# A change to a kernel

A Trainium2 kernel in raw Bass. Each change is traced through the code before it is run; then its result is given, and at the end why.

## The inputs

From the reference program:

~~~python
D_MODEL = 1024
BATCH = 1
SEQ = 512
DEPTH = 2
N_MIXERS = 2
N_A_LAYERS = (DEPTH + 1) // 2
N_B_LAYERS = DEPTH // 2
ATT_HEADS = 16
ATT_KV_HEADS = 4
HEAD_DIM = D_MODEL // ATT_HEADS
GROUP = ATT_HEADS // ATT_KV_HEADS
IDX_HEADS = 8
IDX_DIM = 64
TOPK_MAX = 256
Q_BLOCK = 128
ROPE_THETA = 10000.0
Q_COLS = ATT_HEADS * HEAD_DIM
KV_COLS = ATT_KV_HEADS * HEAD_DIM
IQ_COLS = IDX_HEADS * IDX_DIM
IK_COLS = IDX_DIM
IW_COLS = IDX_HEADS
IN_COLS = Q_COLS + 2 * KV_COLS + IQ_COLS + IK_COLS + IW_COLS
RWKV_HEAD = 64
RWKV_HEADS = D_MODEL // RWKV_HEAD
DECAY_LORA = 64
ICL_LORA = 64
GATE_LORA = 160
LNX_EPS = 64e-5
D_FF = 4 * D_MODEL
NORM_EPS = 1e-6
DEPTH_2 = 1
MIX_WIDTH = D_MODEL
CONV_WIDTH = MIX_WIDTH // 2
CONV_GROUPS = 8
CONV_K = 3
MLSTM_HEADS = 4
MLSTM_V_DIM = (MIX_WIDTH - CONV_WIDTH) // MLSTM_HEADS
MLSTM_QK_DIM = MLSTM_V_DIM // 2
CHUNK = 128
D_FF_2 = 2816
FFN_RESIDUAL_SCALE = 0.5
EPS = 1e-6
NEG_INF = -1e30
W_IN_COLS = sum(IN_SIZES)
def setup_inputs(seed=0):
    out = dict(first_inputs(seed))
    for name, value in second_inputs(seed + 1).items():
        if name != "x":
            out[name + "_2"] = value
    return out
def setup_inputs(seed=0):
    import zlib
    import numpy as np
    out = dict(_drawn_inputs(seed))
    spreads = {}
    factors = {'rwkv_w1': 6.418,
     'rwkv_w2': 6.699,
     'rwkv_lnx_w': 4.32,
     'rwkv_lnx_b': 3.651,
     'conv_b_2': 4.972,
     'gate_i_bias_2': 8.0,
     'mlstm_norm_2': 3.249,
     'norm_ffn2_post_2': 3.633}
    for name, (base, spread) in spreads.items():
        noise = np.random.default_rng([zlib.crc32(name.encode()), seed]).standard_normal(out[name].shape)
        drawn = base * np.exp(spread * noise) if base else spread * noise
        out[name] = __import__('jax').numpy.asarray(drawn.astype(out[name].dtype))
    for name, factor in factors.items():
        out[name] = (out[name] * factor).astype(out[name].dtype)
    return out
~~~

## The kernel

This version passes the check below. Parts that the changes do not touch are left out, as marked.

~~~python
import numpy as np
from contextlib import ExitStack
from itertools import chain
import concourse.bass as bass
from concourse import mybir
from concourse.alu_op_type import AluOpType as ALU
F32 = mybir.dt.float32
F32R = mybir.dt.float32r
I32 = mybir.dt.int32
ACT = mybir.ActivationFunctionType
AX = mybir.AxisListType
P = 128
T = 512
D = 1024
KT = D // P
NB = T // P
HD = 64
# ... lines 18 to 22 left out
BASE = 1 << SEED
TOPK = min(256, T // 4)
D_FF, D_FF2 = 4 * D, 2816
Q_COLS, KV_COLS, IQ_COLS, IK_COLS, IW_COLS = 1024, 256, 512, 64, 8
# ... lines 27 to 89 left out
    def tick(self, *events):
        self.n += self.step
        for e in events:
            assert e not in self.value, e
            self.value[e] = self.n
        return self.sem, self.step
    def at(self, event):
        return self.sem, self.value[event] if event in self.value else self.told[event] if self.told else 1
    def now(self):
        return self.sem, self.n
# ... lines 100 to 102 left out
    def take(self, use, keep=False):
        self.turn = (self.turn + 1) % 8
        while self.turn in self.kept:
            self.turn = (self.turn + 1) % 8
        if keep:
            self.kept.add(self.turn)
        self.holder[use] = self.turn
        return self.turn
    def give(self, use):
        self.kept.discard(self.holder[use])
# ... lines 113 to 125 left out
        self.mix_loaded = new("mix_consts_loaded", 16)
# ... lines 127 to 135 left out
        self.h_hi = new("h_hi_written")
        self.squared = new("squared")
        self.root = new("root_taken")
# ... lines 139 to 145 left out
        self.h_lo = new("h_lo_written")
        self.ssq = new("ssq_added")
        self.rstd = new("rstd_ready")
        self.diag = new("rstd_diagonal")
        self.rb = new("rstd_row_kept")
        self.vector_step = new("vector_step")
# ... lines 152 to 169 left out
        self.bias = new("bias_ready")
# ... lines 171 to 173 left out
        self.recip = new("sums_inverted")
# ... lines 175 to 179 left out
        self.v_kept = new("v_kept")
# ... lines 181 to 184 left out
        self.f_out = new("ffn_out_kept")
        self.normed = new("post_normed")
        self.rw_h = new("rwkv_h")
        self.mixed = new("mixed_with_shift")
# ... lines 189 to 216 left out
        self.gate = new("gate_kept")
        self.mix_kept = new("mixer_kept")
        self.gate_act = new("gate_rows_activated")
        self.row_turned = new("rows_turned")
        self.row = new("rows_ready")
        self.sig = new("o_gated")
        self.mx_scored = new("mixer_scored")
        self.mx_score = new("mixer_scores_kept")
        self.picked = new("row_picked")
        self.mx_arg = new("exponent_argument")
        self.mx_exp = new("exponential")
        self.mx_masked = new("exponential_masked")
        self.weight = new("weighted")
        self.mx_sum = new("values_summed")
        self.num = new("numerator_kept")
        self.head = new("head_ready")
# ... lines 233 to 238 left out
        self.bank = Banks([self.ctx.enter_context(nc.psum_tensor(f"bank{i}", [P, T], F32)) for i in range(8)])
# ... lines 240 to 243 left out
        self.stat = self.sb("stat", [P, 6, NB])
# ... lines 245 to 249 left out
        self.scratch = [self.sb(f"scratch{i}", [P, T]) for i in range(6)]
        self.squares = self.scratch[0:4]
# ... lines 252 to 262 left out
    def sb(self, name, shape, dt=F32, ctx=None, **kw):
        return (ctx or self.ctx).enter_context(self.nc.sbuf_tensor(name, shape, dt, **kw))
    def constants(self, group, ctx=None, **kw):
        t = self.sb(f"const_{group}", [P, sum(_CONST[n].shape[1] for n in GROUPS[group])], F32, ctx, **kw)
        at = 0
# ... lines 268 to 272 left out
    def c(self, name, rows=P):
        return self.consts[name][0:rows, :]
    def vec(self, name, j):
        return self.vecs[:, VAT[name] + j:VAT[name] + j + 1]
# ... lines 277 to 280 left out
        self.Hh = self.sb(f"h_hi{n}", [P, KT, T], F32R, self.op_ctx)
        self.Hl = self.sb(f"h_lo{n}", [P, KT, T], F32R, self.op_ctx)
# ... lines 283 to 360 left out
        for n, (rows, at, nk, cols, width, src) in enumerate(parts):
# ... lines 362 to 374 left out
        name, _, cut = k.pieces[i]
# ... lines 376 to 395 left out
        name, _, cut = k.pieces[i]
# ... lines 397 to 418 left out
def take(k, use, signal, event, keep=False):
    b = k.bank.take(use, keep)
    if b in k.bank.free:
        freed_by, freed_at = k.bank.free[b]
        k.pe.wait_ge(*freed_by.at(freed_at))
    k.bank.frees(use, signal, event)
    return k.bank[use]
# ... lines 426 to 437 left out
def linear_tensor(k, stage, name, kt_all, groups, xh, xl, x_signal, x_event, freed_by, after_strip=None, after_piece=None):
    pe, s, strips, n_pieces = k.pe, k.s, 0, 0
    for cg in range(groups):
        outs = [take(k, (stage, 4 * cg + o), *freed_by(4 * cg + o), keep=True) for o in range(4)]
        for k0 in range(0, kt_all, 4):
            nk = min(4, kt_all - k0)
            i, wh, wl = take_weights(k, name)
            for o in range(4):
                for kt in range(k0, k0 + nk):
                    if o == 0 and cg == 0:
                        pe.wait_ge(*x_signal.at(x_event(kt)))
                    w = slice((kt - k0) * 512 + o * P, (kt - k0) * 512 + o * P + P)
                    mm = mm3(pe, outs[o][:, :], wh[:, w], wl[:, w], xh[:, kt, :], xl[:, kt, :], kt == 0, kt == kt_all - 1)
                events = [(stage, 4 * cg + o)] if k0 + nk == kt_all else []
                if o == 3:
                    events += [("piece", i), (stage, "x", cg, k0)]
                if events:
                    mm.then_inc(*s.linear.tick(*events))
                if k0 + nk == kt_all:
                    k.bank.give((stage, 4 * cg + o))
                if after_strip:
                    after_strip(strips)
                strips += 1
            if after_piece:
                after_piece(n_pieces)
            n_pieces += 1
# ... lines 464 to 507 left out
        scale = k.vec("final_norm", j) if g else 1.0
# ... lines 509 to 515 left out
def add_square(k, engine, adder, stage, j, gained=False):
# ... lines 517 to 549 left out
    k.dve.tensor_tensor(k.diag[:, :, :], k.c("ident").unsqueeze(1).to_broadcast([P, NB, P]),
                        k.stat[:, row, :].unsqueeze(2).to_broadcast([P, NB, P]),
                        ALU.mult).then_inc(*k.s.diag.tick(stage))
# ... lines 553 to 559 left out
    k.dve.tensor_copy(k.rb, k.bank[stage, "rstd"][:, :]).then_inc(*k.s.rb.tick(stage))
# ... lines 561 to 579 left out
    ident = k.c("ident")
# ... lines 581 to 635 left out
    sb = lambda n, sh, dt=F32: k.sb(n, sh, dt, ctx)
    k.rope_t = sb("rope", [P, 2 * T])
    k.Q, k.K, k.V = sb("q_t", [P, KT, T]), sb("k_t", [P, 2, T]), sb("v", [P, NB, KV_COLS])
# ... lines 639 to 683 left out
def index_step_tensor(k, step):
# ... lines 685 to 687 left out
    p0 = HD * (h % 2)
# ... lines 689 to 734 left out
UNITS = [(q, b) for q in range(KT) for b in range(NB)]
RECIP, TURNED, SUMMED = 1, 3, 4
def attention_tensor(k):
    pe, s, N = k.pe, k.s, len(UNITS)
    sums = [take(k, ("o", q), s.h_lo, ("wo", q), keep=True) for q in range(2)]
    for n in range(N + SUMMED):
        if n < N:
# ... lines 742 to 744 left out
            for u in range(2):
                out = take(k, ("logits", n, u), s.shifted, (n, u))
                rows = slice(HD * u, HD * u + HD)
# ... lines 748 to 776 left out
def attention_vector(k):
    dve, s, N = k.dve, k.s, len(UNITS)
# ... lines 779 to 807 left out
def attention_scalar(k):
    act, s, N = k.act, k.s, len(UNITS)
    for n in range(N + SUMMED):
        if n < N:
            w = WIDTH[UNITS[n][1]]
            for u in range(2):
# ... lines 814 to 817 left out
                act.activation(p, p, ACT.Exp, bias=k.small[:, n % 8, 0, u:u + 1], scale=-1.0,
                               accum_out=k.small[:, n % 8, 1, u:u + 1]).then_inc(*s.exp.tick((n, u)))
# ... lines 820 to 840 left out
def dsa_tensor(k):
# ... lines 842 to 844 left out
    for kt in range(KT):
        pe.wait_ge(*s.h_lo.at(("dsa", kt)))
        w = slice(kt * 136, kt * 136 + P)
        mm = mm3(pe, out[:, :], wh[:, w], wl[:, w], k.Hh[:, kt, :], k.Hl[:, kt, :], kt == 0, kt == KT - 1)
# ... lines 849 to 851 left out
    for kt in range(KT):
        w = slice(kt * 136 + IW_COLS, kt * 136 + IW_COLS + P)
        mm = mm3(pe, out[:, :], wh[:, w], wl[:, w], k.Hh[:, kt, :], k.Hl[:, kt, :], kt == 0, kt == KT - 1)
# ... lines 855 to 860 left out
        mm = pe.transpose(out[:, 32 * t:32 * t + 32], k.rel[0][quad, t * P:t * P + P], k.c("ident")[quad, quad])
# ... lines 862 to 873 left out
    for g in range(2):
        outs = [take(k, ("dsa", ("q", 4 * g + o)), s.rope_raw, ("q", 4 * g + o), keep=True) for o in range(4)]
# ... lines 876 to 896 left out
    for k0 in range(0, KT, 4):
# ... lines 898 to 904 left out
        for t in range(NB):
            for kt in range(k0, k0 + 4):
                w, ts = slice((kt - k0) * 512 + KV_COLS, (kt - k0) * 512 + 512), slice(t * P, t * P + P)
# ... lines 908 to 919 left out
def dsa_scalar(k):
# ... lines 921 to 945 left out
    for t in range(NB):
# ... lines 947 to 949 left out
        act.activation(k.V[:, t, :], k.bank["dsa", "v", t][:, 0:KV_COLS], ACT.Copy,
                       scale=k.stat[:, 0, t:t + 1]).then_inc(*s.v_kept.tick(("dsa", t)))
# ... lines 952 to 1008 left out
    name, at = GAIN[stage]
# ... lines 1010 to 1018 left out
def out_proj_vector(k, stage, then, o, before=None):
# ... lines 1020 to 1029 left out
def mlp_tensor(k, l):
    s, stage = k.s, f"mlp{l}"
    def rstd(n):
# ... lines 1033 to 1041 left out
def mlp_vector(k, l, then):
    dve, s, stage = k.dve, k.s, f"mlp{l}"
    def rstd(n):
# ... lines 1045 to 1065 left out
def mlp_scalar(k, l, then):
    act, s, stage = k.act, k.s, f"mlp{l}"
    def root(n):
        if n == 0:
            root_scalar(k, stage)
# ... lines 1071 to 1088 left out
    k.Y = k.sb(f"f_out{tag}", [P, KT, T], F32, ctx)
def gate_of(o):
    return o // 4 * 2 + o % 2, o % 4 // 2
def ffn_tensor(k, tag):
    s, stage = k.s, f"ffn{tag}"
    def rstd(n):
# ... lines 1095 to 1109 left out
        linear_tensor(k, ("f_out", tag, g), "ffn_out", nu, 2, k.Fh, k.Fl, s.u_lo, lambda kt: (tag, g, kt),
                      lambda o: (s.f_out, (tag, g, o)))
    post_norm_tensor(k, "post" + tag)
def ffn_vector(k, tag, x_event, then):
    dve, s, stage = k.dve, k.s, f"ffn{tag}"
    def rstd(n):
# ... lines 1116 to 1157 left out
def ffn_scalar(k, tag, then):
    act, s, stage = k.act, k.s, f"ffn{tag}"
    def root(n):
        if n == 0 and tag == "1":
            final_norm_scalar(k)
        elif n == 0:
            root_scalar(k, stage)
# ... lines 1165 to 1186 left out
def final_norm_vector(k, n):
    dve, s, st = k.dve, k.s, k.stat
    if n == 1:
        sums = k.bank["ffn1", "ssq"][:, 0:2 * NB].rearrange("p (r t) -> p r t", r=2)
# ... lines 1191 to 1197 left out
        dve.tensor_tensor(st[:, 3, :], st[:, 2, :], st[:, 0, :], ALU.mult).then_inc(*s.rstd.tick("both"))
# ... lines 1199 to 1222 left out
        dve.scalar_tensor_tensor(out=r[:, :], in0=k.Y[:, j, :], scalar=k.vec(name, j), in1=k.bank[stage, "rstd"][:, :],
                                 op0=ALU.mult, op1=ALU.mult).then_inc(*s.normed.tick((stage, j)))
# ... lines 1225 to 1250 left out
def mixed(k, mix):
# ... lines 1252 to 1254 left out
    k.R, k.K, k.V = sbr("rw_r", [P, KT, T]), sbr("rw_k", [P, KT, T]), sbr("rw_v", [P, NB, D])
# ... lines 1256 to 1273 left out
    for c, at in ((W_, 0), (A_, HD)):
# ... lines 1275 to 1323 left out
def rwkv_tensor(k):
# ... lines 1325 to 1328 left out
    for g in range(2):
        outs = [take(k, ("rwkv_v", g, t), s.v_kept, ("rwkv", g, t), keep=True) for t in range(NB)]
        for k0 in range(0, KT, 4):
            i, wh, wl = take_weights(k, "v")
            for kt in range(k0, k0 + 4):
# ... lines 1334 to 1336 left out
                for t in range(NB):
                    ts = slice(t * P, t * P + P)
# ... lines 1339 to 1391 left out
def rwkv_scalar(k, mlp_stage):
# ... lines 1393 to 1414 left out
    def keep(stage, name, dst):
        def evacuate(o):
            act.wait_ge(*s.linear.at((stage, o)))
            act.activation(dst[:, o, :], k.bank[stage, o][:, :], ACT.Copy).then_inc(*s.r_kept.tick((name, o)))
            if name == "k":
# ... lines 1420 to 1422 left out
                act.activation(k.scratch[o % 6][:, :], k.K[:, o, :], ACT.Square,
                               scale=k.vec("rwkv_k_k", o)).then_inc(*s.k_sq.tick(o))
# ... lines 1425 to 1447 left out
    for _ in range(4):
        cut_lo(k, min(k.turn("pool", "k") + 1, last))
def core_memory(k, ctx):
    sb = lambda n, sh: k.sb(n, sh, F32, ctx)
# ... lines 1452 to 1481 left out
    for _, n in sorted(((i + 0.5) / steps, n) for n, (_, steps) in enumerate(parts) for i in range(steps)):
        next(parts[n][0], None)
    for part, _ in parts:
        for _ in part:
# ... lines 1486 to 1500 left out
def core_tensor(k):
# ... lines 1502 to 1504 left out
    def head(j):
# ... lines 1506 to 1511 left out
        for _ in range(8):
# ... lines 1513 to 1532 left out
    def gram(j, n):
        left, right, _ = grams(k, j)[n]
        outs = [take(k, ("gram", j, u, n), s.masked, (j, u, n)) for u in range(2)]
        for t in range(NB):
            for u in range(2):
                hs, ts = slice(HD * u, HD * u + HD), slice(t * P, t * P + P)
# ... lines 1539 to 1558 left out
    def invert(j):
        LT, IX, XT = k.LT[j % 2], k.IX[j % 2], k.XT[j % 3]
        for lv in range(SEED, LEVELS + 1):
            for u in range(2):
# ... lines 1563 to 1566 left out
                if lv < LEVELS:
                    out = take(k, ("lx", j, lv, u), s.mx, (j, lv, u))
                    for t in range(NB):
                        ts = slice(t * P, t * P + P)
# ... lines 1571 to 1648 left out
        k.g2_piece, _, _ = take_weights(k, "g2")
# ... lines 1650 to 1652 left out
    mm = pe.matmul(out[:, :], g2[0:32, D + j * P:D + j * P + P], k.SG[0:32, 1, :], start=False, stop=True)
# ... lines 1654 to 1658 left out
def core_vector(k):
# ... lines 1660 to 1665 left out
        at = VAT[name]
# ... lines 1667 to 1672 left out
    def head(j):
        bt, end, mid = k.BT[j % 2], k.PE_[j % 4], k.PM[j % 4]
        K, R = k.K[:, j, :], k.R[:, j, :]
# ... lines 1676 to 1727 left out
        dve.tensor_tensor(k.KD[j % 2], K, DC, ALU.mult).then_inc(*s.prep.tick(("kt", j)))
# ... lines 1729 to 1796 left out
        for _ in range(2 * (KT - 1)):
# ... lines 1798 to 1801 left out
def core_scalar(k):
# ... lines 1803 to 1809 left out
    def head(j):
# ... lines 1811 to 1830 left out
        act.activation(DC, DC, ACT.Exp, scale=-1.0).then_inc(*s.exps.tick(("e2", j)))
        for _ in range(11):
# ... lines 1833 to 1842 left out
        for _ in range(7):
# ... lines 1844 to 1891 left out
def invert_blocks(k, j):
# ... lines 1893 to 1901 left out
    for r in range(1, BASE - 1):
        rows, right = slice(0, r), slice(r + 1, BASE)
# ... lines 1904 to 1911 left out
def core_sync(k):
    sp, s = k.sp, k.s
    N = 2 * NB
    def diagonal(name, b):
        rows = k.io[name][b * BASE:(b + 1) * BASE, :]
        return rows.rearrange("r (n c) -> n r c", n=N)[:, :, b * BASE:(b + 1) * BASE]
    def blocks(ap, b):
        return ap[b * N:(b + 1) * N, :].rearrange("n (r c) -> n r c", c=BASE)
# ... lines 1920 to 1951 left out
def rwkv_out_vector(k):
    dve, s = k.dve, k.s
    def lower(j):
        dve.wait_ge(*s.h_hi.at(("rwkv_wo", j)))
        dve.tensor_tensor(k.Hl[:, j, :], k.scratch[j % 6][:, :], k.Hh[:, j, :], ALU.subtract).then_inc(*s.h_lo.tick(("rwkv_wo", j)))
    for j in range(KT):
# ... lines 1958 to 1967 left out
        dve.tensor_tensor(by_chunk(o), by_chunk(o), k.V[:, :, j * P:(j + 1) * P], ALU.mult).then_inc(*s.mixed.tick(("gated", j)))
        if j:
            lower(j - 1)
    lower(KT - 1)
    dve.wait_ge(*s.x_back.at("x"))
    linear_vector(k, KT, 2, lambda o: out_proj_vector(k, "rwkv_wo", "mlp1", o))
def rwkv_out_scalar(k):
# ... lines 1975 to 1977 left out
    for j in range(KT):
        act.wait_ge(*s.mixed.at(("gated", j)))
        act.activation(k.Hh[:, j, :], k.scratch[j % 6][:, :], ACT.Copy).then_inc(*s.h_hi.tick(("rwkv_wo", j)))
    linear_scalar(k, "rwkv_wo", KT, 2, lambda o: out_proj_scalar(k, "rwkv_wo", "mlp1", o))
def rwkv_out_gpsimd(k):
    k.turn("pool", "g2")
    cut_lo(k, k.place["pool"] + 1)
# ... lines 1985 to 2010 stand in the diff
    pe, s = k.pe, k.s
    for _ in range(5):
        yield
    out = take(k, "mx_ct", s.row, "ct")
    pe.wait_ge(*s.row.at("stabiliser"))
# ... lines 2016 to 2021 stand in the diff
    act.wait_ge(*s.row.at("forget"))
    act.activation(k.e[:, :], k.lf[:, :], ACT.Abs).then_inc(*s.gate_act.tick("abs"))
    act.wait_ge(*s.gate_act.at("abs"))
    act.activation(k.e[:, :], k.e[:, :], ACT.Exp, scale=-1.0).then_inc(*s.gate_act.tick("exp_abs"))
    act.wait_ge(*s.row.at("one_more"))
    act.activation(k.l[:, :], k.u[:, :], ACT.Ln).then_inc(*s.gate_act.tick("ln"))
# ... lines 2028 to 2031 left out
    act.wait_ge(*s.row.at("stabiliser"))
    act.activation(k.en[:, :], k.dz[:, :], ACT.Exp, scale=-1.0).then_inc(*s.gate_act.tick("en"))
def gate_rows_vector(k):
    dve, s = k.dve, k.s
    e, u, l, dz, cn, lf, nm = (b[:, :] for b in (k.e, k.u, k.l, k.dz, k.cn, k.lf, k.nm))
    dve.wait_ge(*s.gate_act.at("gates"))
# ... lines 2038 to 2062 left out
    dve.scalar_tensor_tensor(out=lf, in0=lf, scalar=0.0, in1=l, op0=ALU.min, op1=ALU.subtract).then_inc(*s.row.tick())
    dve.wait_ge(*s.row.now())
    dve.tensor_tensor_scan(u, k.ones_r[:, :], lf, 0.0, ALU.mult, ALU.add).then_inc(*s.row.tick())
    yield
    dve.wait_ge(*s.row.now())
    dve.tensor_tensor(cn, cn, u, ALU.subtract).then_inc(*s.row.tick())
    dve.wait_ge(*s.row.now())
    dve.tensor_tensor_scan(l, cn, cn, -3.0e38, ALU.max, ALU.max).then_inc(*s.row.tick())
    dve.wait_ge(*s.row.now())
    dve.tensor_tensor(u, u, l, ALU.add).then_inc(*s.row.tick())
    yield
    dve.tensor_copy(k.e[:, :], cn).then_inc(*s.row.tick())
    dve.wait_ge(*s.row.now())
    dve.tensor_copy(k.e[BWD, :], k.cn[BWD, ::-1]).then_inc(*s.row.tick())
    dve.tensor_scalar(k.nm[FWD, :], k.l[FWD, :], -1.0, None, ALU.mult).then_inc(*s.row.tick())
    dve.tensor_scalar(k.nm[BWD, :], k.l[BWD, ::-1], -1.0, None, ALU.mult).then_inc(*s.row.tick())
# ... lines 2079 to 2085 stand in the diff
    i, wh, wl = take_weights(k, "gates")
    for kt in range(KT):
        pe.wait_ge(*s.h_lo.at(("mix", kt)))
        w = slice(kt * P, kt * P + P)
        mm = mm3(pe, out[:, :], wh[:, w], wl[:, w], k.Hh[:, kt, :], k.Hl[:, kt, :], kt == 0, kt == KT - 1)
    mm.then_inc(*s.linear.tick("gates", ("piece", i)))
    rstd_sum_tensor(k, "mix", s.ssq_pool)
    rstd_spread_tensor(k, "mix", s.rb, "mix")
    steps = gate_rows_tensor(k)
    step = lambda n: next(steps, None)
    from_h = lambda kt: ("mix", kt)
    linear_tensor(k, "mq", "mq", KT, 1, k.Hh, k.Hl, s.h_lo, from_h, lambda o: (s.mix_kept, ("mq", o)), None, step)
    outs = [take(k, ("mv", t), s.v_kept, ("mix", t), keep=True) for t in range(NB)]
    for k0 in range(0, KT, 4):
        i, wh, wl = take_weights(k, "mv")
        for kt in range(k0, k0 + 4):
            w = slice((kt - k0) * T, (kt - k0) * T + T)
            for t in range(NB):
                ts = slice(t * P, t * P + P)
                mm = mm3(pe, outs[t][:, :], k.Hh[:, kt, ts], k.Hl[:, kt, ts], wh[:, w], wl[:, w], kt == 0, kt == KT - 1)
        mm.then_inc(*s.linear.tick(("piece", i), *(["mv"] if k0 else [])))
        step(k0)
    for t in range(NB):
        k.bank.give(("mv", t))
# ... lines 2110 to 2170 stand in the diff
    act.dma_start(k.const_mix[:, :], k.io["const_mix"]).then_inc(*s.mix_loaded.tick("mix"))
    cut_hi(k, k.turn("act", "gates") + 1)
    root_scalar(k, "mix")
    act.wait_ge(*s.mix_kept.at("gates"))
    act.activation(k.GT[:, :], k.GT[:, :], ACT.Identity, bias=k.vec("gates", 0)).then_inc(*s.gate_act.tick("gates"))
    steps = gate_rows_scalar(k)
    step = lambda n: next(steps, None)
    linear_scalar(k, "mq", KT, 1, None, step)
    for k0 in range(0, KT, 4):
        cut_hi(k, k.turn("act", "mv") + 1)
        step(k0)
    for t in range(NB):
# ... lines 2183 to 2189 stand in the diff
    for name in ("cg", "hc", "bg", "mo"):
        linear_scalar(k, name, KT, 1, gate if name == "mo" else None, step)
    for o in range(4):
        act.wait_ge(*s.mix_kept.at(("bg", o)))
        act.wait_ge(*s.linear.at(x_used("mo", 1, o)))
        act.activation(k.Hh[:, o, :], k.U[:, o, 1:T + 1], ACT.Copy).then_inc(*s.h_hi.tick(("mixed", o)))
    mlstm_scalar(k)
# ... lines 2197 to 2237 stand in the diff
    dve.wait_ge(*s.rb.at("mix"))
    dve.tensor_tensor(k.GT[:, :], k.bank["gates"][:, :], k.rb, ALU.mult).then_inc(*s.mix_kept.tick("gates"))
    steps = gate_rows_vector(k)
    step = lambda n: next(steps, None)
    def q_out(o):
        dve.wait_ge(*s.linear.at(("mq", o)))
        dve.tensor_tensor(k.QK[:, o, :], k.bank["mq", o][:, :], k.rb, ALU.mult).then_inc(*s.mix_kept.tick(("mq", o)))
    def cg_out(o):
        dve.wait_ge(*s.linear.at(("cg", o)))
        dve.tensor_tensor(k.U[:, o, 1:T + 1], k.bank["cg", o][:, :], k.rb, ALU.mult).then_inc(*s.mix_kept.tick(("cg", o)))
    def hc_out(o):
        u = k.U[:, o, 1:T + 1]
        dve.wait_ge(*s.mix_kept.at(("cg", o)))
        dve.tensor_tensor(u, u, k.rb, ALU.mult).then_inc(*s.vector_step.tick())
        dve.wait_ge(*s.linear.at(("hc", o)))
# ... lines 2253 to 2259 stand in the diff
                          ALU.add).then_inc(*s.vector_step.tick())
        for tap in (1, 2):
            dve.wait_ge(*s.vector_step.now())
            dve.scalar_tensor_tensor(out=y, in0=k.U[:, o, tap:tap + T], scalar=k.vec("conv_w_2", 4 * tap + o), in1=y, op0=ALU.mult,
                                     op1=ALU.add).then_inc(*s.vector_step.tick())
        dve.wait_ge(*s.vector_step.now())
        dve.tensor_tensor(y, y, k.rb, ALU.mult).then_inc(*s.vector_step.tick())
        dve.wait_ge(*s.vector_step.now())
        dve.wait_ge(*s.linear.at(("bg", o)))
        dve.tensor_tensor(k.U[:, o, 1:T + 1], y, k.bank["bg", o][:, :], ALU.mult).then_inc(*s.mix_kept.tick(("bg", o)))
    def o_out(o):
        dve.wait_ge(*s.linear.at(("mo", o)))
        dve.tensor_tensor(k.OS[:, o, :], k.bank["mo", o][:, :], k.rb, ALU.mult).then_inc(*s.mix_kept.tick(("mo", o)))
    def y_out(o):
        if o == 0:
            dve.wait_ge(*s.h_lo.at(("mixed", KT - 1)))
        dve.wait_ge(*s.linear.at(("mix_out", o)))
        dve.tensor_copy(k.Y[:, o, :], k.bank["mix_out", o][:, :]).then_inc(*s.f_out.tick(("mix", o)))
# ... lines 2278 to 2282 left out
        linear_vector(k, KT, 1, out, None, step)
    for o in range(4):
        dve.wait_ge(*s.h_hi.at(("mixed", o)))
        dve.tensor_tensor(k.Hl[:, o, :], k.U[:, o, 1:T + 1], k.Hh[:, o, :], ALU.subtract).then_inc(*s.h_lo.tick(("mixed", o)))
    mlstm_vector(k)
# ... lines 2288 to 2338 stand in the diff
    linear_gpsimd(k, "mq", KT, 1)
    linear_gpsimd(k, "mv", KT, 1)
# ... lines 2341 to 2350 stand in the diff
    v0 = [p[0] for p in k.pieces].index("v")
    with k.ctx:
        with ExitStack() as ctx:
            k.xin, k.vecs_in = k.sb("x_in", [P, NB, D], F32, ctx), k.sb("vecs_in", [P, 2, P], F32, ctx)
            load_x_tensor(k)
# ... lines 2356 to 2423 left out
def host_arrays(inputs):
    rows = []
# ... lines 2426 to 2441 left out
def program(nc, arrays, told=None):
    io = {}
    for name, a in arrays.items():
        io[name] = nc.dram_tensor(f"in_{name}", a.shape, F32, kind="ExternalInput").ap()
    io["x_kept"] = nc.dram_tensor("x_kept", [P, KT, T], F32).ap()
    for name in ("triangles", "inverses", "inverses_t"):
        io[name] = nc.dram_tensor(name, [P, 2 * T], F32).ap()
    io["out"] = nc.dram_tensor("out", _OUT, F32, kind="ExternalOutput").ap()
# ... lines 2450 to 2461 left out
~~~

## The check

Each version is built for the chip and then run in the instruction-level simulator with its race detector on. The run must end, and the outputs must be finite and agree with the reference within bounds. A version can fail by a data race, a semaphore race, a deadlock, NaN or inf, wrong values, a read of memory that it has not written, or a refusal by the build. The simulator fills memory that was never written with NaN and refuses most reads of bytes that still belong to an earlier tile. The race detector takes semaphore waits and drains, with what follows from them, as order. Queue order serves between TensorE's matmuls and transposes, except in the row-tile case below; on another engine it does not order a compute instruction's write after an earlier compute instruction's read, whatever the distance. It also counts as data races, when nothing orders them, two engines on one PSUM bank and 32-partition quadrant, reads included; two matmuls from different row tiles of one tiling mode into one bank and quadrant; and two Pool instructions in which different Q7 cores both read or both write the same 16 partitions, the cores being counted from each operand's start partition. A wait on an engine's compute instruction covers its earlier compute instructions. Most reads of SBUF or PSUM bytes last written under another tensor's name are refused, padding included.

## Change 1, to the kernel above

~~~diff
--- before.py
+++ after.py
@@ -1985,26 +1985,39 @@
     linear_gpsimd(k, "rwkv_wo", KT, 2)
 NH, DK = 4, 64
 FWD, BWD = slice(0, 32), slice(32, 64)
-MX_ITEMS = [(h, d, n, si) for h in range(NH) for d in range(2)
-            for n, si in enumerate(range(NB) if d == 0 else range(NB - 1, -1, -1))]
-MX_AHEAD = 3
+MX_GROUPS = [(h, d) for h in range(NH) for d in range(2)]
+NG = len(MX_GROUPS)
+VW = P + 2
 def mixer_memory(k, ctx):
     sb = lambda n, sh: k.sb(n, sh, F32, ctx)
     k.const_mix = k.constants("mix", ctx)
-    k.QK, k.V, k.OS = sb("mx_qk", [P, 4, T]), sb("mx_v", [P, NB, T]), sb("mx_o", [P, 4, T])
+    k.QK, k.V, k.OS = sb("mx_qk", [P, 4, T]), sb("mx_v", [P, NB, NH, VW]), sb("mx_o", [P, 4, T])
     k.U = sb("mx_u", [P, 4, T + 2])
-    k.S_, k.NS = sb("mx_s", [P, NB, T]), sb("mx_num", [P, 2, NH, T])
+    k.S_, k.Y = sb("mx_s", [P, NB, T]), sb("mx_y", [P, KT, T])
     k.GT = sb("mx_gates", [P, T])
     k.ones_r, k.lf, k.e, k.u, k.l, k.dz, k.cn, k.nm, k.en = (
         sb(f"mx_row_{n}", [HD, T]) for n in ("one", "lf", "e", "u", "l", "dz", "c", "nm", "en"))
-    k.CT = sb("mx_ct", [P, NB, HD])
+    k.CT, k.NCT, k.EN = (sb(f"mx_{n}", [P, NB, HD]) for n in ("ct", "less_ct", "ent"))
+    k.R, k.SS = sb("mx_recip", [P, NG, NB]), sb("mx_squares", [P, NH, NB])
     k.mx_scores = [[k.S_[:, si, :] for si in range(NB)], [k.U[:, si, 1:T + 1] for si in range(NB)]]
-    k.Y = k.NS[:, :, :, :].rearrange("p d h t -> p (d h) t")
-def item_tokens(item):
-    _, d, _, si = item
-    return slice(si * P, T) if d == 0 else slice(0, si * P + P)
-def mx_scratch(k, n):
-    return k.scratch[n % 6][:, :]
+def mx_tiles(k, g):
+    return [k.scratch[3 * (g % 3) + i][:, :] if g % 3 < 2 else k.Y[:, NH + i, :] for i in range(3)]
+def head_out(k, h):
+    return k.Y[:, h, :]
+def off_diagonal(d):
+    for n, si in enumerate(range(NB - 1) if d == 0 else range(NB - 1, 0, -1)):
+        ts = slice(si * P + P, T) if d == 0 else slice(0, si * P)
+        yield si, ts, (1, 2, 1)[n], (0, 0, 3 * P)[n]
+def weight_block(k, g, si, tb):
+    tiles = mx_tiles(k, g)
+    if si == tb:
+        return tiles[0][:, si * P:si * P + P]
+    for s, ts, tile, at in off_diagonal(MX_GROUPS[g][1]):
+        if s == si:
+            return tiles[tile][:, at + tb * P - ts.start:at + tb * P - ts.start + P]
+def gate_column(g):
+    h, d = MX_GROUPS[g]
+    return slice(32 * d + h, 32 * d + h + 1)
 def row_of(d):
     return slice(32 * d, 32 * d + 4)
 def gate_rows_tensor(k):
@@ -2016,6 +2029,11 @@
     for t in range(NB):
         mm = pe.transpose(out[:, HD * t:HD * t + HD], k.e[:, t * P:t * P + P], k.c("ident", HD)[:, 0:HD])
     mm.then_inc(*s.row_turned.tick("ct"))
+    out = take(k, "mx_en", s.row, "en")
+    pe.wait_ge(*s.gate_act.at("en"))
+    for t in range(NB):
+        mm = pe.transpose(out[:, HD * t:HD * t + HD], k.en[:, t * P:t * P + P], k.c("ident", HD)[:, 0:HD])
+    mm.then_inc(*s.row_turned.tick("en"))
 def gate_rows_scalar(k):
     act, s = k.act, k.s
     yield
@@ -2079,7 +2097,11 @@
     dve.tensor_copy(k.dz[FWD, :], k.u[FWD, :]).then_inc(*s.row.tick())
     dve.tensor_copy(k.dz[BWD, :], k.u[BWD, ::-1]).then_inc(*s.row.tick("stabiliser"))
     dve.wait_ge(*s.row_turned.at("ct"))
+    dve.tensor_scalar(k.NCT[:, :, :], k.bank["mx_ct"][:, 0:NB * HD].rearrange("p (c r) -> p c r", c=NB), -1.0, None,
+                      ALU.mult).then_inc(*s.row.tick())
     dve.tensor_copy(k.CT[:, :, :], k.bank["mx_ct"][:, 0:NB * HD]).then_inc(*s.row.tick("ct"))
+    dve.wait_ge(*s.row_turned.at("en"))
+    dve.tensor_copy(k.EN[:, :, :], k.bank["mx_en"][:, 0:NB * HD]).then_inc(*s.row.tick("en"))
 def mixer_tensor(k):
     pe, s, c = k.pe, k.s, k.c
     out = take(k, "gates", s.mix_kept, "gates")
@@ -2110,61 +2132,61 @@
     for name in ("cg", "hc", "bg", "mo"):
         linear_tensor(k, name, name, KT, 1, k.Hh, k.Hl, s.h_lo, from_h, lambda o: (s.mix_kept, (name, o)), None, step)
     mlstm_tensor(k)
-    linear_tensor(k, "mix_out", "mix_out", KT, 2, k.Hh, k.Hl, s.h_lo, lambda kt: ("mixed", kt), lambda o: (s.f_out, ("mix", o)))
+    def turn_heads(n):
+        if n in (2, 3):
+            head_turned_tensor(k, n)
+    linear_tensor(k, "mix_out", "mix_out", KT, 2, k.Hh, k.Hl, s.h_lo, lambda kt: ("mixed", kt), lambda o: (s.f_out, ("mix", o)),
+                  turn_heads)
     post_norm_tensor(k, "mixpost")
 def mlstm_tensor(k):
-    pe, s, c, N = k.pe, k.s, k.c, len(MX_ITEMS)
-    den = take(k, "den", s.gate_act, "den", keep=True)
-    for m in range(N + MX_AHEAD):
-        if m < N:
-            h, d, n, si = MX_ITEMS[m]
-            if n == 0:
-                if d == 0:
-                    p0 = DK * (h % 2)
-                    for b in range(NB):
-                        out = take(k, ("mx_score", h, b), s.mx_score, (h, b))
-                        pe.wait_ge(*s.mix_kept.at(("mq", h // 2)))
-                        pe.wait_ge(*s.mix_kept.at(("mq", 2 + h // 2)))
-                        pe.matmul(out[:, :], k.QK[p0:p0 + DK, 2 + h // 2, b * P:(b + 1) * P], k.QK[p0:p0 + DK, h // 2, :],
-                                  start=True, stop=True).then_inc(*s.mx_scored.tick((h, b)))
-                out = take(k, ("mx_row", h, d), s.mx_arg, m + NB - 1, keep=True)
-                take(k, ("mx_sum", h, d), s.num, (d, h), keep=True)
-                pe.wait_ge(*s.mix_loaded.at("mix"))
-                pe.wait_ge(*s.row.at("stabiliser"))
-                pe.matmul(out[:, :], c("row_pick")[row_of(d), h * P:h * P + P], k.nm[row_of(d), :], start=True,
-                          stop=True).then_inc(*s.picked.tick(("nm", h, d)))
-            if n == NB - 1:
-                k.bank.give(("mx_row", h, d))
-        if m >= MX_AHEAD:
-            h, d, n, si = MX_ITEMS[m - MX_AHEAD]
-            ts, w = item_tokens(MX_ITEMS[m - MX_AHEAD]), mx_scratch(k, 4 + m - MX_AHEAD)
-            if m == MX_AHEAD:
-                pe.wait_ge(*s.v_kept.at(("mix", NB - 1)))
-            pe.wait_ge(*s.weight.at(m - MX_AHEAD))
-            pe.matmul(k.bank["mx_sum", h, d][:, ts], k.V[:, si, h * P:h * P + P], w[:, ts], start=(n == 0), stop=(n == NB - 1))
-            pe.matmul(den[32 * d:32 * d + 32, ts], c("one_col")[:, 32 - h:64 - h], w[:, ts], start=(n == 0 and h == 0),
-                      stop=(n == NB - 1 and h == NH - 1)).then_inc(*s.mx_sum.tick(m - MX_AHEAD))
-            if n == NB - 1:
-                k.bank.give(("mx_sum", h, d))
-    k.bank.give("den")
-    ss = take(k, "head_squares", s.gate_act, "head_root", keep=True)
-    for h in range(NH + 1):
-        if h < NH:
-            for d in range(2):
-                out = take(k, ("mx_den", d, h), s.head, ("scaled", d, h))
-                pe.wait_ge(*s.row.at("den"))
-                pe.matmul(out[:, :], c("row_pick")[row_of(d), h * P:h * P + P], k.e[row_of(d), :], start=True,
-                          stop=True).then_inc(*s.picked.tick(("den", d, h)))
-        if h:
-            pe.wait_ge(*s.squared.at(("head", h - 1)))
-            pe.matmul(ss[0:32, :], c("one_col")[:, 33 - h:65 - h], mx_scratch(k, 4 + N + h - 1), start=(h == 1),
-                      stop=(h == NH)).then_inc(*s.mx_sum.tick(("squares", h - 1)))
-    k.bank.give("head_squares")
-    for h in range(NH):
-        out = take(k, ("mx_rstd", h), s.head, ("normed", h))
-        pe.wait_ge(*s.row.at("head_rstd"))
-        pe.matmul(out[:, :], c("row_pick")[0:4, h * P:h * P + P], k.u[0:4, :], start=True,
-                  stop=True).then_inc(*s.picked.tick(("rstd", h)))
+    pe, s, c = k.pe, k.s, k.c
+    def scores(h, b):
+        p0 = DK * (h % 2)
+        out = take(k, ("mx_score", h, b), s.mx_score, (h, b))
+        pe.wait_ge(*s.mix_kept.at(("mq", h // 2)))
+        pe.wait_ge(*s.mix_kept.at(("mq", 2 + h // 2)))
+        pe.matmul(out[:, :], k.QK[p0:p0 + DK, 2 + h // 2, b * P:(b + 1) * P], k.QK[p0:p0 + DK, h // 2, :],
+                  start=True, stop=True).then_inc(*s.mx_scored.tick((h, b)))
+    def pick(g):
+        h, d = MX_GROUPS[g]
+        out = take(k, ("mx_row", g), s.mx_exp, ("rows", g))
+        pe.matmul(out[:, :], c("row_pick")[row_of(d), h * P:h * P + P], k.nm[row_of(d), :], start=True,
+                  stop=True).then_inc(*s.picked.tick(g))
+    def sums(g):
+        h, d = MX_GROUPS[g]
+        outs = [take(k, ("mx_sum", g, i), *((s.head, ("added", g, 2 * i + 1)) if d else (s.num, (g, 2 * i + 1)))) for i in range(2)]
+        pe.wait_ge(*s.weight.at(g))
+        for tb in range(NB):
+            seen = range(tb + 1) if d == 0 else range(tb, NB)
+            for si in seen:
+                mm = pe.matmul(outs[tb // 2][:, tb % 2 * VW:tb % 2 * VW + VW], weight_block(k, g, si, tb), k.V[:, si, h, :],
+                               start=(si == seen[0]), stop=(si == seen[-1]))
+        mm.then_inc(*s.mx_sum.tick(g))
+    for b in range(NB):
+        scores(0, b)
+    pe.wait_ge(*s.mix_loaded.at("mix"))
+    pe.wait_ge(*s.row.at("stabiliser"))
+    pick(0)
+    pick(1)
+    pe.wait_ge(*s.v_kept.at(("mix", NB - 1)))
+    pe.wait_ge(*s.row.at("v_ones"))
+    for g in range(NG):
+        h, d = MX_GROUPS[g]
+        if h + 1 < NH:
+            for b in (2 * d, 2 * d + 1):
+                scores(h + 1, b)
+        if g + 2 < NG:
+            pick(g + 2)
+        sums(g)
+    for h in range(2):
+        head_turned_tensor(k, h)
+def head_turned_tensor(k, h):
+    pe, s = k.pe, k.s
+    out = take(k, ("mx_head", h), s.head, ("gated", h))
+    pe.wait_ge(*s.head.at(("normed", h)))
+    for tb in range(NB):
+        mm = pe.transpose(out[:, tb * P:tb * P + P], head_out(k, h)[:, tb * P:tb * P + P], k.c("ident"))
+    mm.then_inc(*s.picked.tick(("head", h)))
 def mixer_scalar(k):
     act, s = k.act, k.s
     act.wait_ge(*s.x.at(("post1", KT - 1)))
@@ -2183,7 +2205,7 @@
         act.wait_ge(*s.linear.at("mv"))
         if t == 0:
             act.wait_ge(*s.rstd.at("mix"))
-        act.activation(k.V[:, t, :], k.bank["mv", t][:, :], ACT.Copy, scale=k.stat[:, 0, t:t + 1]).then_inc(*s.v_kept.tick(("mix", t)))
+        act.activation(k.V[:, t, :, 0:P], k.bank["mv", t][:, :].rearrange("p (h v) -> p h v", h=NH), ACT.Copy, scale=k.stat[:, 0, t:t + 1]).then_inc(*s.v_kept.tick(("mix", t)))
     def gate(o):
         act.wait_ge(*s.mix_kept.at(("mo", o)))
         act.activation(k.OS[:, o, :], k.OS[:, o, :], ACT.Sigmoid).then_inc(*s.sig.tick(o))
@@ -2197,41 +2219,78 @@
     linear_scalar(k, "mix_out", KT, 2, lambda o: square_scalar(k, "mixpost", o, k.Y[:, o, :], (s.f_out, ("mix", o)), s.ssq))
     post_norm_scalar(k, "mixpost", "ffn2")
 def mlstm_scalar(k):
-    act, s, N = k.act, k.s, len(MX_ITEMS)
-    for m in range(N + MX_AHEAD):
-        if m < N:
-            h, d, n, si = MX_ITEMS[m]
-            if n == 0 and d == 0:
-                for b in range(NB):
-                    act.wait_ge(*s.mx_scored.at((h, b)))
-                    if h >= 2:
-                        act.wait_ge(*s.weight.at(8 * (h - 2) + 7))
-                    elif h == 1:
-                        act.wait_ge(*s.h_lo.at(("mixed", 3)))
-                    act.activation(k.mx_scores[h % 2][b], k.bank["mx_score", h, b][:, :], ACT.Copy,
-                                   scale=DK ** -0.5).then_inc(*s.mx_score.tick((h, b)))
-            w = mx_scratch(k, 4 + m)[:, item_tokens(MX_ITEMS[m])]
-            act.wait_ge(*s.mx_arg.at(m))
-            act.activation(w, w, ACT.Exp).then_inc(*s.mx_exp.tick(m))
-        if m >= MX_AHEAD:
-            h, d, n, si = MX_ITEMS[m - MX_AHEAD]
-            if n == NB - 1:
-                act.wait_ge(*s.mx_sum.at(m - MX_AHEAD))
-                act.activation(k.NS[:, d, h, :], k.bank["mx_sum", h, d][:, :], ACT.Copy).then_inc(*s.num.tick((d, h)))
-    act.activation(k.e[:, :], k.bank["den"][0:HD, :], ACT.Abs).then_inc(*s.gate_act.tick("den"))
-    for h in range(NH):
-        act.wait_ge(*s.head.at(("sum", h)))
-        act.activation(mx_scratch(k, 4 + N + h), k.NS[:, 0, h, :], ACT.Square).then_inc(*s.squared.tick(("head", h)))
-    act.wait_ge(*s.mx_sum.at(("squares", NH - 1)))
-    act.activation(k.u[0:32, :], k.bank["head_squares"][0:32, :], ACT.Sqrt, bias=k.c("eps")[0:32, 0:1],
-                   scale=1.0 / P).then_inc(*s.gate_act.tick("head_root"))
+    act, s = k.act, k.s
+    def scores(h, b):
+        act.wait_ge(*s.mx_scored.at((h, b)))
+        if h >= 2:
+            act.wait_ge(*s.weight.at(2 * (h - 2) + 1))
+        elif h == 1:
+            act.wait_ge(*s.h_lo.at(("mixed", 3)))
+        act.activation(k.mx_scores[h % 2][b], k.bank["mx_score", h, b][:, :], ACT.Copy,
+                       scale=DK ** -0.5).then_inc(*s.mx_score.tick((h, b)))
+    def exponents(g):
+        h, d = MX_GROUPS[g]
+        tiles, row = mx_tiles(k, g), k.bank["mx_row", g]
+        bias = lambda si: k.CT[:, si, gate_column(g)]
+        act.wait_ge(*s.mx_arg.at(g))
+        act.wait_ge(*s.row.at("ct"))
+        if g >= 3:
+            act.wait_ge(*s.mx_sum.at(g - 3))
+        for si, ts, tile, at in off_diagonal(d):
+            act.activation(tiles[tile][:, at:at + ts.stop - ts.start], row[:, ts], ACT.Exp, bias=bias(si)).then_inc(
+                *s.mx_exp.tick(("off", g, si)))
+        for si in range(NB):
+            block = tiles[0][:, si * P:si * P + P]
+            act.activation(block, block, ACT.Exp, bias=bias(si)).then_inc(
+                *s.mx_exp.tick(*([("diagonal", g), ("rows", g)] if si == NB - 1 else [])))
+    def denominator(g):
+        act.wait_ge(*s.mx_sum.at(g))
+        for i in range(2):
+            act.activation(k.R[:, g, 2 * i:2 * i + 2], k.bank["mx_sum", g, i][:, P:P + VW + 1:VW], ACT.Abs).then_inc(
+                *s.gate_act.tick(*([("den", g)] if i else [])))
+    def numerator(g):
+        h, d = MX_GROUPS[g]
+        if d == 0:
+            act.wait_ge(*s.row.at(("recip", g)))
+        else:
+            act.wait_ge(*s.head.at(("added", g, NB - 1)))
+        for tb in range(NB):
+            block = head_out(k, h)[:, tb * P:tb * P + P]
+            if d == 0:
+                act.activation(block, k.bank["mx_sum", g, tb // 2][:, tb % 2 * VW:tb % 2 * VW + P], ACT.Copy,
+                               scale=k.R[:, g, tb:tb + 1]).then_inc(*s.num.tick((g, tb)))
+            else:
+                act.activation(k.Y[:, KT - 1, tb * P:tb * P + P], block, ACT.Square,
+                               accum_out=k.SS[:, h, tb:tb + 1]).then_inc(*s.squared.tick(*([("head", h)] if tb == NB - 1 else [])))
+    def root(h):
+        act.wait_ge(*s.squared.at(("head", h + 1)))
+        act.activation(k.SS[:, h:h + 2, :], k.SS[:, h:h + 2, :], ACT.Sqrt, bias=k.c("eps")[:, 0:1],
+                       scale=1.0 / P).then_inc(*s.gate_act.tick(("head_root", h)))
+    for b in range(NB):
+        scores(0, b)
+    for g in range(NG + 3):
+        if g < NG:
+            exponents(g)
+        if 2 <= g < NG + 2:
+            denominator(g - 2)
+            if g % 2 == 0:
+                numerator(g - 2)
+        if g < NG - 2:
+            for b in (2 * (g % 2), 2 * (g % 2) + 1):
+                scores(g // 2 + 1, b)
+        if g >= 3 and g % 2 == 0:
+            numerator(g - 3)
+        if g == 6:
+            root(0)
+    root(2)
     for h in range(NH):
         act.wait_ge(*s.head.at(("gated", h)))
-        act.activation(k.Hh[:, 4 + h, :], mx_scratch(k, 8 + N + h), ACT.Copy).then_inc(*s.h_hi.tick(("mixed", 4 + h)))
+        act.activation(k.Hh[:, 4 + h, :], k.OS[:, h, :], ACT.Copy).then_inc(*s.h_hi.tick(("mixed", 4 + h)))
 def mixer_vector(k):
     dve, s = k.dve, k.s
     dve.memset(k.U[:, :, 0:T + 2:T + 1], 0.0).then_inc(*s.row.tick("pad"))
     dve.memset(k.ones_r[:, :], 1.0).then_inc(*s.row.tick("ones"))
+    dve.memset(k.V[:, :, :, P:VW], 1.0).then_inc(*s.row.tick("v_ones"))
     rstd_vector(k, "mix")
     keep_rstd_vector(k, "mix")
     dve.wait_ge(*s.linear.at("gates"))
@@ -2253,7 +2312,7 @@
         dve.wait_ge(*s.vector_step.now())
         dve.tensor_tensor(u, u, k.bank["hc", o][:, :], ALU.mult).then_inc(*s.mix_kept.tick(("hc", o)))
     def bg_out(o):
-        y = mx_scratch(k, o)
+        y = k.scratch[o][:, :]
         dve.wait_ge(*s.mix_kept.at(("hc", o)))
         dve.wait_ge(*s.row.at("pad"))
         dve.tensor_scalar(y, k.U[:, o, 0:T], k.vec("conv_w_2", o), k.vec("conv_b_2", o), ALU.mult,
@@ -2288,51 +2347,78 @@
     linear_vector(k, KT, 2, y_out)
     post_norm_vector(k, "mixpost", "norm_mix_post_2", 1.0, lambda j: ("post1", j), "ffn2")
 def mlstm_vector(k):
-    dve, s, N = k.dve, k.s, len(MX_ITEMS)
-    for m in range(N + MX_AHEAD):
-        if m < N:
-            h, d, n, si = MX_ITEMS[m]
-            ts = item_tokens(MX_ITEMS[m])
-            if m >= 6:
-                dve.wait_ge(*s.mx_sum.at(m - 6))
-            if m == 0:
-                dve.wait_ge(*s.row.at("ct"))
-            if n == 0:
-                dve.wait_ge(*s.picked.at(("nm", h, d)))
-            dve.tensor_scalar(mx_scratch(k, 4 + m)[:, ts], k.bank["mx_row", h, d][:, ts], k.CT[:, si, 32 * d + h:32 * d + h + 1], 0.0,
-                              ALU.add, ALU.min).then_inc(*s.mx_arg.tick(m))
-        if m >= MX_AHEAD:
-            h, d, n, si = MX_ITEMS[m - MX_AHEAD]
-            ts = item_tokens(MX_ITEMS[m - MX_AHEAD])
-            w = mx_scratch(k, 4 + m - MX_AHEAD)[:, ts]
-            dve.wait_ge(*s.mx_masked.at(m - MX_AHEAD))
+    dve, s = k.dve, k.s
+    blocks = lambda ap: ap.rearrange("p (c t) -> p c t", c=NB)
+    def arguments(g):
+        dve.wait_ge(*s.picked.at(g))
+        dve.wait_ge(*s.row.at("ct"))
+        if g >= 3:
+            dve.wait_ge(*s.mx_sum.at(g - 3))
+        dve.tensor_tensor(blocks(mx_tiles(k, g)[0]), blocks(k.bank["mx_row", g][:, :]),
+                          k.NCT[:, :, gate_column(g)].to_broadcast([P, NB, P]), ALU.min).then_inc(*s.mx_arg.tick(g))
+    def weights(g):
+        h, d = MX_GROUPS[g]
+        tiles, scores = mx_tiles(k, g), k.mx_scores[h % 2]
+        for si, ts, tile, at in off_diagonal(d):
+            w = tiles[tile][:, at:at + ts.stop - ts.start]
             dve.wait_ge(*s.mx_score.at((h, si)))
-            dve.tensor_tensor(w, w, k.mx_scores[h % 2][si][:, ts], ALU.mult).then_inc(*s.weight.tick(m - MX_AHEAD))
-    dve.wait_ge(*s.gate_act.at("den"))
-    dve.tensor_tensor(k.e[:, :], k.e[:, :], k.en[:, :], ALU.max).then_inc(*s.row.tick("den_max"))
-    dve.wait_ge(*s.row.at("den_max"))
-    dve.reciprocal(k.e[:, :], k.e[:, :]).then_inc(*s.row.tick("den"))
-    for h in range(NH):
-        for d in range(2):
-            dve.wait_ge(*s.picked.at(("den", d, h)))
-            dve.wait_ge(*s.num.at((d, h)))
-            dve.tensor_tensor(k.NS[:, d, h, :], k.NS[:, d, h, :], k.bank["mx_den", d, h][:, :],
-                              ALU.mult).then_inc(*s.head.tick(("scaled", d, h)))
-        dve.wait_ge(*s.head.at(("scaled", 1, h)))
-        dve.tensor_tensor(k.NS[:, 0, h, :], k.NS[:, 0, h, :], k.NS[:, 1, h, :], ALU.add).then_inc(*s.head.tick(("sum", h)))
-    dve.wait_ge(*s.gate_act.at("head_root"))
-    dve.reciprocal(k.u[0:32, :], k.u[0:32, :]).then_inc(*s.row.tick("head_rstd"))
-    for h in range(NH):
-        o = mx_scratch(k, 8 + N + h)
-        dve.wait_ge(*s.picked.at(("rstd", h)))
-        dve.wait_ge(*s.head.at(("sum", h)))
-        dve.scalar_tensor_tensor(out=o, in0=k.NS[:, 0, h, :], scalar=k.vec("mlstm_norm_2", h), in1=k.bank["mx_rstd", h][:, :],
-                                 op0=ALU.mult, op1=ALU.mult).then_inc(*s.head.tick(("normed", h)))
-        dve.wait_ge(*s.head.at(("normed", h)))
+            dve.wait_ge(*s.mx_exp.at(("off", g, si)))
+            dve.tensor_tensor(w, w, scores[si][:, ts], ALU.mult).then_inc(*s.vector_step.tick())
+        dve.wait_ge(*s.mx_score.at((h, NB - 1)))
+        dve.wait_ge(*s.mx_masked.at(g))
+        for si in range(NB):
+            w = tiles[0][:, si * P:si * P + P]
+            dve.tensor_tensor(w, w, scores[si][:, si * P:si * P + P], ALU.mult).then_inc(*s.weight.tick(*([g] if si == NB - 1 else [])))
+    def divide(g):
+        h, d = MX_GROUPS[g]
+        r = k.R[:, g, :]
+        dve.wait_ge(*s.gate_act.at(("den", g)))
+        dve.wait_ge(*s.row.at("en"))
+        dve.tensor_tensor(r, r, k.EN[:, :, 32 * d + h], ALU.max).then_inc(*s.row.tick())
+        dve.wait_ge(*s.row.now())
+        dve.reciprocal(r, r).then_inc(*s.row.tick(("recip", g)))
+        if d:
+            dve.wait_ge(*s.row.now())
+            for tb in range(NB):
+                block = head_out(k, h)[:, tb * P:tb * P + P]
+                dve.wait_ge(*s.num.at((g - 1, tb)))
+                dve.scalar_tensor_tensor(out=block, in0=k.bank["mx_sum", g, tb // 2][:, tb % 2 * VW:tb % 2 * VW + P],
+                                         scalar=k.R[:, g, tb:tb + 1], in1=block, op0=ALU.mult, op1=ALU.add).then_inc(
+                    *s.head.tick(("added", g, tb)))
+    def normalise(h0):
+        dve.wait_ge(*s.gate_act.at(("head_root", h0)))
+        dve.reciprocal(k.SS[:, h0:h0 + 2, :], k.SS[:, h0:h0 + 2, :]).then_inc(*s.row.tick())
+        dve.wait_ge(*s.row.now())
+        for h in (h0, h0 + 1):
+            o = blocks(head_out(k, h))
+            dve.tensor_tensor(o, o, k.SS[:, h, :].unsqueeze(2).to_broadcast([P, NB, P]), ALU.mult).then_inc(*s.head.tick(("normed", h)))
+    def gate(h):
+        o = k.OS[:, h, :]
+        dve.wait_ge(*s.picked.at(("head", h)))
         dve.wait_ge(*s.sig.at(h))
-        dve.tensor_tensor(o, o, k.OS[:, h, :], ALU.mult).then_inc(*s.head.tick(("gated", h)))
+        dve.scalar_tensor_tensor(out=o, in0=k.bank["mx_head", h][:, :], scalar=k.vec("mlstm_norm_2", h), in1=o,
+                                 op0=ALU.mult, op1=ALU.mult).then_inc(*s.head.tick(("gated", h)))
+    def lower(h):
         dve.wait_ge(*s.h_hi.at(("mixed", 4 + h)))
-        dve.tensor_tensor(k.Hl[:, 4 + h, :], o, k.Hh[:, 4 + h, :], ALU.subtract).then_inc(*s.h_lo.tick(("mixed", 4 + h)))
+        dve.tensor_tensor(k.Hl[:, 4 + h, :], k.OS[:, h, :], k.Hh[:, 4 + h, :], ALU.subtract).then_inc(*s.h_lo.tick(("mixed", 4 + h)))
+    for g in range(NG + 2):
+        if g < NG:
+            arguments(g)
+        if 1 <= g <= NG:
+            weights(g - 1)
+        if g >= 2:
+            divide(g - 2)
+        if g == 7:
+            normalise(0)
+    gate(0)
+    gate(1)
+    normalise(2)
+    lower(0)
+    lower(1)
+    gate(2)
+    gate(3)
+    lower(2)
+    lower(3)
 def mixer_gpsimd(k):
     pool, s = k.pool, k.s
     cut_lo(k, k.turn("pool", "gates") + 1)
@@ -2341,10 +2427,11 @@
     for name in ("cg", "hc", "bg", "mo"):
         linear_gpsimd(k, name, KT, 1)
     pool.wait_ge(*s.mix_loaded.at("mix"))
-    for m, (h, d, n, si) in enumerate(MX_ITEMS):
-        block = mx_scratch(k, 4 + m)[:, si * P:si * P + P]
-        pool.wait_ge(*s.mx_exp.at(m))
-        pool.tensor_tensor(block, block, k.c("s_ge_t" if d else "s_le_t"), ALU.mult).then_inc(*s.mx_masked.tick(m))
+    for g, (h, d) in enumerate(MX_GROUPS):
+        tile = mx_tiles(k, g)[0].rearrange("p (c t) -> p c t", c=NB)
+        pool.wait_ge(*s.mx_exp.at(("diagonal", g)))
+        pool.tensor_tensor(tile, tile, k.c("s_ge_t" if d else "s_le_t").unsqueeze(1).to_broadcast([P, NB, P]),
+                           ALU.mult).then_inc(*s.mx_masked.tick(g))
     linear_gpsimd(k, "mix_out", KT, 2)
     post_norm_gpsimd(k, "ffn2")
 def build(k):
~~~

### Trace

1. Hunks in order.
 - Constants and memory: `V` becomes [P,4,4,130]. `NS` gives way to its own `Y` [P,8,512]. `NCT`, `EN`, `R`, `SS` are new. `mx_tiles`, `off_diagonal`, `weight_block` are new.
 - Gate rows: a second transpose bank `mx_en`, copies into `NCT` and `EN`, events `row_turned "en"` and `row "en"`.
 - `mixer_tensor`/`mlstm_tensor`: groups (h,d), operands swapped so tokens are output partitions, and heads turned back. Heads 2 and 3 are turned inside `mix_out`.
 - Scalar: strided V copy, exponents, Abs denominators, numerators, squares, roots.
 - Vector: ones memset, arguments, weights, divide, normalise, gate, lower.
 - Pool: one mask per group.

2. Layout of the weight tiles. For d=0, `off_diagonal` gives si=0, 384 columns in tile 1 at 0; si=1, 256 columns in tile 2 at 0; si=2, 128 columns in tile 1 at 384. For d=1: si=3 (384), si=2 (256), si=1 (128 at 384). Nothing overlaps and tile 1 ends at 512. `at + tb * P - ts.start` for si=1, tb=3 gives 384-256=128, inside tile 2. All ten (si,tb) pairs of each direction resolve.

3. Arithmetic. The old argument was min(row+ct, 0). The new one is min(row, -ct), then Exp with bias ct: the same value. Off the diagonal there is no clamp, but `nm` is the negated running maximum, so row+ct is at most 0 for the pairs kept. Diagonal blocks are masked by Pool with `s_ge_t` or `s_le_t`, as before.

4. Sum banks. Each bank holds two token blocks at columns 0 and 130, 260 of 512 in all. Does `start` for tb=1 spoil tb=0? The Trainium skill's PSUM page says the bits of the whole bank are cleared, not the data, and tb=0's group has already stopped. The numbers stand. `P:P + VW + 1:VW` is 128:259:130, columns 128 and 258, exactly the first ones column of each block.

5. V. `dve.memset(k.V[:, :, :, P:VW], 1.0)` and ScalarE's `[..., 0:P]` writes are disjoint. PE waits `v_kept` for t=3 and `row.at("v_ones")` before the first sum. What of the early memset against the previous phase's bytes? It stands beside the `U` and `ones_r` memsets. The preceding norm code is left out, so its exact waits are not visible. No printed line shows a conflict.

6. Bank rotation, numbering takes from the first score. s00..s03 are slots 0-3, r0 and r1 4-5, s10 and s11 6-7, r2 slot 0, S0 slots 1-2, s12 slot 3, s13 slot 4 (frees r0), r3 slot 5 (r1), S1 slots 6-7. At g=2: s20 slot 0 (r2), s21 slot 1 (S0a), r4 slot 2 (S0b), S2 slots 3-4. S0a needs `num (0,1)`. ScalarE g=2 runs exponents(2), denominator(0), numerator(0), and only then scores(2,0). DVE g=2 runs arguments(2), weights(1), divide(0), all fed by earlier PE work. No cycle.

7. Middle trip, g=3: s22 slot 5 (r3), s23 slot 6 (S1a), r5 slot 7 (S1b). S1a needs `added (1,1)`. DVE g=3 reaches divide(1) after weights(2), and ScalarE issued denominator(1) before waiting for scores (2,2),(2,3). At g=4, numerator(2) frees S2 for s31 and r6. At g=5, s33 and r7 need divide(3), and `den 3` precedes the score copies. Those close too.

8. Tail: S6 takes slots 4-5 (r6, S4a) and numerator(4) is at ScalarE g=6. S7 takes 6-7 (S4b, s32). root(0) follows numerator(3). DVE reaches normalise(0) at g=7, after the root. ScalarE's g=8 does denominator(6), numerator(6), numerator(5); g=9 denominator(7); g=10 numerator(7). DVE's last trip g=9 does divide(7). Every event waited on is ticked.

9. Heads inside `mix_out`: heads 0 and 1 take slots 0-1, the kept outputs 2-5, heads 2 and 3 slots 6-7 after strips 2 and 3. Those strips use only kt 0..3, whose `h_lo` precedes mlstm. gate(0), gate(1) precede normalise(2), so head 2's `normed` is reachable before kt=4 is required. Does PE's first piece need ScalarE's later cuts? The printed pattern `cut_hi(k, k.turn(...) + 1)` works one piece ahead, so the last `mo` turn would prepare it; `linear_scalar` itself is left out.

10. Tile reuse. Tiles recur every three groups. DVE and ScalarE both wait `mx_sum.at(g - 3)` before writing. Pool follows `("diagonal", g)`, DVE follows `mx_masked` and `("off", g, si)`, PE follows `weight.at(g)`, the last DVE multiply, which covers the `vector_step` ones. Initial `scratch` reads from `bg_out` are behind `h_hi mixed 3`, itself behind `bg`.

11. Score storage: h=2 waits weight(1), h=3 waits weight(3), the last readers of each set. h=1 writes into `U` after `h_lo ("mixed", 3)`, which follows both ScalarE's and DVE's reads.

12. Is the square dump `Y[:, 7]` a same-engine write after write? numerator(1) is at g=4 and numerator(3) at g=6. The latter waits added(3), which follows `den 3`, issued on ScalarE at g=5 after numerator(1). Pairs 3 to 5 and 5 to 7 are joined by den(5) and den(7) alike.

13. `Y` hand-over: ScalarE writes the head, DVE adds after `num`, ScalarE squares after `added`, DVE normalises after `head_root`, PE turns after `normed`, and `y_out` comes after gates that waited `picked`. Weight tiles Y[4..6] last serve g=5, consumed before den(5). `OS`: sigmoid, gate, Hh copy, subtraction, each awaited.

14. `EN`. PE waits `gate_act.at("en")` within the row step, before hc. ScalarE's en waits only `stabiliser`, emitted by DVE before it waits for `ct`. Some ScalarE yields between are left out. At most a few steps precede it, and cuts one piece ahead would not need PE past its stall. This is the least visible place. Values: |sum| is maxed with exp(-m) per token and row 32d+h, as before.

15. Operands: `c("eps")[:, 0:1]` now needs 128 rows. Its contents are left out, though the constant tile has P partitions. Each DVE instruction has one PSUM tensor at most. Pool touches SBUF only. Picks at row tile 32 go to banks freed by a reader's wait. New SBUF is 128+2048+192 bytes per partition; the total cannot be formed from the printed lines.

16. Weighing: nothing printed fails. The riskiest new access is the transposed head read from `Y`, closed by `pe.wait_ge(*s.head.at(("normed", h)))`; the riskiest order is PE's wait for `en`, which rests partly on unseen steps. The forecast is that the version passes, with a small chance of a deadlock there or of a space refusal.

Verdict before the run: it passes the check (chance of passing: 82 in 100).

### Result

The version passed the check. It also gave the right result on a Trainium2 chip.

## Why change 1 passed

A near version failed with a data race:

~~~text
PsumBankConflict: PSUM bank conflict (core 0): Activation READ(bank7) and the earlier DVE READ(bank7) both use PSUM bank 7, partitions 0-31, and nothing orders them: the earlier instruction is DVE instruction #1350 and engine Activation is only synchronized with DVE instructions through #1349.
Prior Instruction I-17942 : DVE TensorTensor wait:S[rows_ready]>=28 out=[dt.float32@scratch0_set:[[512, 128], [1, 512]]] in=[dt.float32@bank7_set:[[512, 128], [1, 512]], dt.float32@mx_less_ct_set:[[256, 128], [64, 4], [0, 128]]] op=AluOpType.min  update:S[exponent_argument]++1
[cut]
~~~

From that version to this one:

~~~diff
--- before.py
+++ after.py
@@ -2233,5 +2233,5 @@
         tiles, row = mx_tiles(k, g), k.bank["mx_row", g]
         bias = lambda si: k.CT[:, si, gate_column(g)]
-        act.wait_ge(*s.picked.at(g))
+        act.wait_ge(*s.mx_arg.at(g))
         act.wait_ge(*s.row.at("ct"))
         if g >= 3:
@@ -2240,5 +2240,4 @@
             act.activation(tiles[tile][:, at:at + ts.stop - ts.start], row[:, ts], ACT.Exp, bias=bias(si)).then_inc(
                 *s.mx_exp.tick(("off", g, si)))
-        act.wait_ge(*s.mx_arg.at(g))
         for si in range(NB):
             block = tiles[0][:, si * P:si * P + P]
@@ -2272,12 +2271,13 @@
     for g in range(NG + 3):
         if g < NG:
-            h, d = MX_GROUPS[g]
-            if h + 1 < NH:
-                for b in (2 * d, 2 * d + 1):
-                    scores(h + 1, b)
             exponents(g)
         if 2 <= g < NG + 2:
             denominator(g - 2)
-        if g >= 3:
+            if g % 2 == 0:
+                numerator(g - 2)
+        if g < NG - 2:
+            for b in (2 * (g % 2), 2 * (g % 2) + 1):
+                scores(g // 2 + 1, b)
+        if g >= 3 and g % 2 == 0:
             numerator(g - 3)
         if g == 6:
~~~

Both engines read `k.bank["mx_row", g]`. DVE's `arguments(g)` takes the row into tile 0 with `ALU.min`. ScalarE's `exponents(g)` feeds `row[:, ts]` straight to `ACT.Exp` for the off-diagonal pieces. Both instructions cover all partitions, so they share one bank in all four quadrants.

In this version `act.wait_ge(*s.mx_arg.at(g))` stands before the off-diagonal loop, so DVE's read has completed first. That wait also implies the matmul, since DVE waited for `s.picked.at(g)`. The bank's release event, `("rows", g)`, therefore covers both readers.

The near version waited there only for `s.picked.at(g)` and reached `mx_arg` after the loop. Its message gives a DVE READ of bank7 by a `TensorTensor` with `op=AluOpType.min`, input `mx_less_ct_set` and update `exponent_argument`. That is `arguments(g)`, with ScalarE synchronized only through DVE #1349. `scratch0_set` leaves g = 0, 3 or 6. The Activation instruction is cut off, but it can only be the off-diagonal Exp: the diagonal Exp reads the tile, and the bank passes to another use only after `("rows", g)`, which follows the `mx_arg` wait in both versions. The other lines of the diff move `scores` and `numerator` calls; none of them orders DVE's read of the row before that Exp.

The deciding rule is in the message: two engines on one bank and partitions need order, reads included. The Trainium skill's PSUM page agrees: colliding ScalarE and VectorE reads raise an error and mostly return wrong data on trn2. The near version on a chip: not run.

The trace in hindsight. The forecast was right. The pass rested on steps 6 to 8, where the slot and trip counts recount correctly, and on steps 10 to 13 for order between engines. The place the near version broke was not examined: no step asks whether DVE and ScalarE read `mx_row` together. Step 10 treats tile reuse, and step 15 says only that picks go to "banks freed by a reader's wait". Step 16 ranked other places as riskiest. Steps 5, 9, 14 and 15 leaned partly on left-out lines: the earlier phase's waits, `linear_scalar`, the row-step yields, the 128-row `eps` and the space total. The result settles these doubts for the simulator and build; the chip run gave the right result.

To carry over. When a change makes a second engine read a PSUM bank directly, check that a wait on the first reader's completion stands before that read; a shared wait on the producing matmul leaves the two reads unordered.
